# A change to a kernel

A Trainium2 kernel in raw Bass. Each change is traced through the code before it is run; then its result is given, and at the end why.

## The inputs

From the reference program:

~~~python
D_MODEL = 1024
BATCH = 1
SEQ = 256
DEPTH = 1
D_CONV = D_MODEL // 2
D_POOL = D_MODEL // 2
D_SC = D_MODEL // 2
CONV_A_K = 31
SC_K = 3
POOL_WINDOWS = (2, 4, 8, 16)
N_POOL_GROUPS = len(POOL_WINDOWS)
POOL_GROUP_DIM = D_POOL // N_POOL_GROUPS
POOL_OUT_DIM = D_MODEL // N_POOL_GROUPS
MAX_WINDOW = max(POOL_WINDOWS)
N_BRANCH = 3
PROJ_SPLITS = (D_CONV, 2 * D_CONV, 2 * D_CONV + D_POOL, 2 * D_CONV + D_POOL + D_SC,
               2 * D_CONV + D_POOL + 2 * D_SC, 2 * D_CONV + D_POOL + 3 * D_SC)
D_IN_PROJ = 2 * D_CONV + D_POOL + 3 * D_SC + N_BRANCH * D_MODEL
N_MEM = 256
XATTN_HEADS = 4
XATTN_HEAD_DIM = D_MODEL // XATTN_HEADS
MOE_GROUPS = 4
EXPERTS_PER_GROUP = 4
N_EXPERTS = MOE_GROUPS * EXPERTS_PER_GROUP
EXPERT_TOP_K = 2
D_EXPERT = D_MODEL // 4
EPS = 1e-6
DEPTH_2 = 2
N_MIXERS = 2
N_NSA_LAYERS = (DEPTH_2 + 1) // 2
N_DIFF_LAYERS = DEPTH_2 // 2
HEAD_DIM = 64
ROPE_DIM = HEAD_DIM // 4
ROPE_THETA = 500000.0
NSA_HEADS = D_MODEL // HEAD_DIM
def setup_inputs(seed=0):
    out = dict(first_inputs(seed))
    for name, value in second_inputs(seed + 1).items():
        if name != "x":
            out[name + "_2"] = value
    return out
def setup_inputs(seed=0):
    import zlib
    import numpy as np
    out = dict(_drawn_inputs(seed))
    spreads = {}
    factors = {'ln_a_g': 2.955,
     'ln_a_b': 2.871,
     'pool_scale': 4.573,
     'norm_x_g': 8.0,
     'norm_mem_g': 4.842,
     'b_rg': 8.0,
     'b_re': 8.0,
     'norm_f_g': 3.289,
     'ln_mix_g_2': 8.0,
     'ln_mlp_g_2': 2.886,
     'b_ada_2': 2.696,
     'nsa_b_gate_2': 8.0,
     'nsa_q_gain_2': 8.0,
     'nsa_k_gain_2': 8.0,
     'nsa_pe_k_2': 8.0,
     'nsa_pe_v_2': 3.385,
     'diff_q_gain_2': 8.0,
     'diff_k_gain_2': 8.0,
     'diff_lk1_2': 3.752,
     'diff_lq2_2': 8.0,
     'diff_lk2_2': 8.0,
     'diff_subln_g_2': 172.739}
    for name, (base, spread) in spreads.items():
        noise = np.random.default_rng([zlib.crc32(name.encode()), seed]).standard_normal(out[name].shape)
        drawn = base * np.exp(spread * noise) if base else spread * noise
        out[name] = __import__('jax').numpy.asarray(drawn.astype(out[name].dtype))
    for name, factor in factors.items():
        out[name] = (out[name] * factor).astype(out[name].dtype)
    return out
~~~

## The kernel

This version passes the check below. Parts that the changes do not touch are left out, as marked.

~~~python
from contextlib import ExitStack
import numpy as np
import concourse.bass as bass
from concourse import mybir
F32 = mybir.dt.float32
F32R = mybir.dt.float32r
BF16 = mybir.dt.bfloat16
I32 = mybir.dt.int32
ALU = mybir.AluOpType
ACT = mybir.ActivationFunctionType
AXX = mybir.AxisListType.X
P = 128
T = 256
D = 1024
KB = D // P
# ... lines 16 to 46 left out
def shape_constants():
    c = {}
    c["ident"] = np.eye(P, dtype=np.float32)
    c["ones"] = np.ones((P, P), np.float32)
# ... lines 51 to 91 left out
CONST = [("ident", P), ("ones", P), ("causal", P), ("rotate", P), ("halves", P), ("cmp_mask", 32),
# ... lines 93 to 98 left out
    src = {"mix_g": rows(a["norm_mix_g"][0]), "conv_b": rows(a["conv_a_b"][0]), "ln_g": rows(a["ln_a_g"][0]),
           "ln_b": rows(a["ln_a_b"][0]), "pool_s": rows(a["pool_scale"][0]), "x_g": rows(a["norm_x_g"][0]),
           "mem_g": rows(a["norm_mem_g"][0]), "ffn_g": rows(a["norm_ffn_g"][0]), "f_g": rows(a["norm_f_g"]),
           "mix2_g": a["ln_mix_g_2"].rearrange("l (b f) -> (l b) f", f=P),
           "mlp2_g": a["ln_mlp_g_2"].rearrange("l (b f) -> (l b) f", f=P),
           "conv_c": a["conv_c_w"][0].rearrange("k (b f) -> (k b) f", f=P), "cond": rows(a["c_2"][0]),
# ... lines 105 to 121 left out
class Turn:
# ... lines 123 to 125 left out
    def at(self, kind, n):
        return n if self.reg is None else self.reg * self.step[kind] + n
# ... lines 128 to 135 left out
def panel_plan(a):
# ... lines 137 to 154 left out
    add("w_o", [cols(a["w_o"][0], i * HID) for i in range(4)])
    add("x_q", [cols(a["w_xq"][0], i * HID) for i in range(4)])
    add("x_o", [cols(a["w_xo"][0], i * HID) for i in range(4)])
# ... lines 158 to 160 left out
    moe = [gate(0), up(0)]
    for e in range(EXPERTS - 1):
        moe += [gate(e + 1), up(e + 1), down(e)]
    add("moe", moe + [down(EXPERTS - 1)])
# ... lines 165 to 168 left out
    add("n_o", [cols(a["nsa_w_out_2"][0], i * HID) for i in range(4)])
# ... lines 170 to 180 left out
    add("d_o", [cols(a["diff_w_out_2"][0], i * HID) for i in range(4)])
    add("mlp1", mlp(1))
    return plan, first
def fill_plan():
    first, count, at = {}, {}, 0
    for name, n in (("x_t", 4), ("vecs", 1), ("mix_stat", 1), ("a_gate", 2), ("mem_t", 4), ("a_val", 2), ("mem_stat", 1),
                    ("c_x", 2), ("c_c", 2), ("c_b", 2), ("u_pool", 2), ("gates", 12), ("x_k", 4), ("ln_stat", 1), ("x_v", 2), ("lv_stat", 1),
                    ("x_v2", 2), ("c_out", 4), ("a_out", 4), ("pool_out", 4), ("w_o", 4), ("x_stat", 1),
                    ("x_q", 4), ("x_att", 2 * X_HEADS), ("x_o", 4), ("ffn_stat", 1), ("router", 1),
                    ("moe_head", 1), ("gate_rows", 8), ("moe_up0", 1), ("moe", 30), ("mod0", 1), ("f_stat", 1), ("n_stat", 1), ("n_q", 4),
                    ("n_kc", 1), ("n_vc", 1), ("n_ks", 1), ("n_vs", 1), ("n_kw", 1), ("n_vw", 1), ("n_gate", 1),
                    ("n_sums", 1), ("cmp_hid", 2), ("n_spread", 6), ("cmp_out", 1), ("n_rope", 4), ("cmp_stat", 1), ("n_rope2", 2),
                    ("cmp_score", 1), ("n_att_head", 4), ("cmp_turn", 2), ("n_att", 4 * HEADS - 4), ("n_o", 4), ("m0_stat", 1), ("mlp0", CHUNKS), ("mod1", 1),
                    ("d_stat", 1), ("d_q", 4), ("d_k", 4), ("d_sums", 1), ("d_v", 2), ("d_spread", 8),
                    ("d_v2", 1), ("d_rope", 4), ("d_v3", 1), ("d_rope2", 4), ("d_att", 3 * DIFF_HEADS), ("s_sums", 1), ("s_spread", 4), ("d_o", 4),
# ... lines 196 to 200 left out
def program(nc, a, out):
    plan, PN = panel_plan(a)
    FL, FL_N = fill_plan()
    ctx = ExitStack()
    with ctx:
# ... lines 206 to 208 left out
        NORMS = ("x", "ffn", "f", "n", "m0", "d", "m1")
        PER_NORM = {"squared": 4, "summed": 1, "scaled": 4, "hi": 4, "ready": 4}
        def shared(name):
# ... lines 212 to 214 left out
            before = [t for t in NORMS[:NORMS.index(tag)] if not (t == "f" and what in ("scaled", "hi", "ready"))]
            return "norm_" + what, PER_NORM[what] * len(before)
        def sig(name, n):
            return S(name), n + shared(name)[1]
        def S(name):
            name = shared(name)[0]
            if name not in sems:
                sems[name] = ctx.enter_context(nc.semaphore(name))
            return sems[name]
# ... lines 224 to 226 left out
        x_t = sb("x_t", [P, KB, T])
        h_hi = sb("h_hi", [P, KB, T], F32R)
        h_lo = sb("h_lo", [P, KB, T], F32R)
# ... lines 230 to 234 left out
        ident, ones = const["ident"], const["ones"]
# ... lines 236 to 241 left out
        norm = sb("norm", [P, 3, T])
# ... lines 243 to 245 left out
        router_w = sb("router_w", [P, KB, 20])
        router_b = sb("router_b", [P, 20])
        gate_w = sb("gate_w", [P, KB, 48])
        gate_b = sb("gate_b", [P, 48])
        lam_in = sb("lam_in", [P, 4, HD])
        mod = sb("mod", [P, 48])
        mod_g = sb("mod_g", [P, 16])
        gain2 = sb("gain2", [P, KB])
        cond = sb("cond", [P, KB])
# ... lines 255 to 257 left out
        def blk(i, n=1):
            return arena[:, i * T:(i + n) * T].rearrange("p (b t) -> p b t", b=n)
# ... lines 260 to 263 left out
        def bank(f):
            return ring[f % BANKS]
# ... lines 266 to 273 left out
        SQX, Q, X_P, X_PT = 40, 48, 0, 4
# ... lines 275 to 316 left out
        def moe_fill(e):
            return FL["moe_head"] if e == 0 else FL["moe"] + 2 * (e - 1)
        def up_fill(e):
            return FL["moe_up0"] if e == 0 else FL["moe"] + 2 * (e - 1) + 1
# ... lines 321 to 364 left out
        def drained_wait(eng, f):
            eng.wait_ge(S(f"drained{f % BANKS}"), f // BANKS + 1)
        block = ctx.enter_context(nc.Block())
        @block.sync
        def _(sp):
# ... lines 370 to 372 left out
            for name, per, source in (("gates", 4, gates_source), ("moe", 12, moe_source),
                                      ("mlp0", 8, mlp_source(0)), ("mlp1", 8, mlp_source(1))):
                head = {"gates": 0, "moe": 2, "mlp0": 1, "mlp1": 1}[name]
# ... lines 376 to 389 left out
        def _(pool):
# ... lines 391 to 401 left out
            for name, n in CONST:
                if name not in ("ident", "ones"):
# ... lines 404 to 461 left out
            pool.wait_ge(S("xo_ready"), 4)
            ada_loads(0)
            pool.wait_ge(S("no_ready"), 4)
# ... lines 465 to 467 left out
        def _(pe):
            turn = Turn()
            use = {"acc": 0}
            def mm(dst, lhs, rhs, start, stop, **kw):
                return nc.tensor.matmul(dst, lhs, rhs, start=start, stop=stop, **kw)
            def open_fill(f):
                if f >= BANKS:
                    pe.wait_ge(S(f"drained{f % BANKS}"), turn.at("bank", f // BANKS))
            def open_panel(p):
                pe.wait_ge(S("panel_split"), turn.at("panel", p + 1))
            def linear(p, f, nk, nb, hi, lo, ready=None, dst=None):
# ... lines 479 to 481 left out
                for b in range(nb):
                    if b % 2 == 0:
                        open_fill(f + b // 2)
                    o = bank(f + b // 2)[:, (b % 2) * T:(b % 2 + 1) * T]
                    for k in range(nk):
                        if ready and b == 0:
                            ready(k)
                        c = slice(b * P, (b + 1) * P)
                        mm(o, wh[:, k, c], hi(k), k == 0, False)
                        mm(o, wh[:, k, c], lo(k), False, False)
                        last = mm(o, wl[:, k, c], hi(k), False, k == nk - 1)
                last.then_inc(S("panel_done"), 1)
            def linear_rows(p, f, ready=None):
                open_panel(p)
                wh = w_hi[p % SPL][:].rearrange("p (k n) -> p k n", k=KB)
                wl = w_lo[p % SPL][:].rearrange("p (k n) -> p k n", k=KB)
                open_fill(f)
                for t in range(2):
                    o = bank(f)[:, t * T:(t + 1) * T]
                    for k in range(KB):
                        if ready and t == 0:
                            ready(k)
                        c = slice(t * P, (t + 1) * P)
                        mm(o, h_hi[:, k, c], wh[:, k, :], k == 0, False)
                        mm(o, h_hi[:, k, c], wl[:, k, :], False, False)
                        last = mm(o, h_lo[:, k, c], wh[:, k, :], False, k == KB - 1)
                last.then_inc(S("panel_done"), 1)
            def h_ready(sem):
                def ready(k):
# ... lines 511 to 520 stand in the diff
                for k in range(n):
                    if n < KB and k == 0:
                        pe.wait_ge(S(sem), 1)
                    elif n == KB and k % 2 == 0:
                        pe.wait_ge(*sig(sem, k // 2 + 1))
                    last = mm(bank(f)[:, 0:T], ones[:], src(k), k == 0, k == n - 1)
                last.then_inc(S(tag + "_summed"), 1)
            pe.wait_ge(S("ident_landed"), 16)
            def turn_rows(name, at0, sem):
                for i in range(4):
                    f = FL[name] + i
                    open_fill(f)
                    for b in range(2):
# ... lines 534 to 538 left out
            turn_rows("x_t", 0, "x_turned")
            pe.wait_ge(S("vecs_landed"), 16 * N_VEC_DMA)
            pe.wait_ge(S("gains_landed"), 16 * 2 * len(GAIN_ROWS))
            open_fill(FL["vecs"])
# ... lines 543 to 546 left out
            stats("mix", lambda k: blk(SQ + k)[:, 0], "mix_squared")
            full("a_gate", h_ready("mix_ready"))
            pe.wait_ge(S("mem_landed"), 16)
            turn_rows("mem_t", 2048, "mem_turned")
            full("a_val")
            stats("mem", lambda k: blk(SQ + k)[:, 0], "mem_squared")
            for name in ("c_x", "c_c", "c_b", "u_pool"):
                full(name)
            pe.wait_ge(S("consts_landed"), 16 * N_CONST_DMA)
            with pe.Fori(0, LOOP_TRIPS) as r:
                turn.reg, turn.step = r, {"panel": 4, "bank": 1}
                for j in range(4):
                    linear(PN["gates"] + j, FL["gates"] + j, KB, 2, lambda k: h_hi[:, k, :], lambda k: h_lo[:, k, :])
                turn.reg = None
            full("x_k", h_ready("mem_ready"))
            stats("ln", lambda k: blk(SIG, 4)[:, k], "conv_done", n=4)
            for i in range(4):
                linear_rows(PN["x_v"] + i, x_v_fill(i))
                if i == 1:
                    stats("lv", lambda k: blk(CX, 4)[:, k], "conv_squared", n=4)
# ... lines 567 to 569 left out
            pe.wait_ge(S("a_split"), 1)
            for i in range(2):
                linear(PN["a_out"] + i, FL["a_out"] + 2 * i, 4, 4, lambda k: h_hi[:, k, :], lambda k: h_lo[:, k, :])
            pe.wait_ge(S("p_split"), 1)
            p = PN["pool_out"]
            open_panel(p)
            for g in range(4):
                f = FL["pool_out"] + g
                open_fill(f)
                for b in range(2):
                    c = slice(g * 256 + b * P, g * 256 + (b + 1) * P)
                    o = bank(f)[:, b * T:(b + 1) * T]
                    mm(o, w_hi[p % SPL][:, c], h_hi[:, 4 + g, :], True, False)
# ... lines 583 to 590 stand in the diff
                open_fill(f)
                if h == 0:
                    for i in range(4):
                        drained_wait(pe, FL["x_q"] + i)
                for t in range(2):
                    for k in range(2):
                        last = mm(bank(f)[:, t * T:(t + 1) * T], blk(Q, 8)[:, 2 * h + k, t * P:(t + 1) * P],
                                  blk(KEYS, 8)[:, 2 * h + k, :], k == 0, k == 1)
                last.then_inc(S("x_scored"), 1)
            x_scores(0)
            x_scores(1)
            for h in range(X_HEADS):
                f = FL["x_att"] + t_fill(h, X_HEADS)
                open_fill(f)
# ... lines 605 to 608 left out
                                                   blk(X_P + 2 * (h % 2), 2)[:, t, m * P:(m + 1) * P], ident[:])
                last.then_inc(S("x_p_turned"), 1)
                if h + 2 < X_HEADS:
                    x_scores(h + 2)
                drained_wait(pe, f)
                vals = blk(VALS, 8).rearrange("p (t c) n -> p t (c n)", t=2)
                for d in range(2):
                    for m in range(2):
                        last = mm(acc[h][:, d * T:(d + 1) * T], vals[:, m, h * 256 + d * P:h * 256 + (d + 1) * P],
                                  blk(X_PT + 2 * (h % 2), 2)[:, m], m == 0, m == 1)
                last.then_inc(S("x_o_done"), 1)
            def pairs_ready(sem):
                def ready(k):
# ... lines 622 to 629 stand in the diff
            pe.wait_ge(S("small_landed"), 16 * N_SMALL_DMA)
            for t in range(2):
                for k in range(KB):
                    last = mm(bank(f)[:, t * 32:t * 32 + 20], blk(SQX, 8)[:, k, t * P:(t + 1) * P], router_w[:, k, :],
                              k == 0, k == KB - 1)
            last.then_inc(S("routed"), 1)
            ready = h_ready("ffn_ready")
            linear(PN["moe"], moe_fill(0), KB, 2, lambda k: h_hi[:, k, :], lambda k: h_lo[:, k, :], ready)
            pe.wait_ge(S("gates_made"), 1)
            for e in range(EXPERTS):
                f = FL["gate_rows"] + e // 2
                if e % 2 == 0:
                    open_fill(f)
                for t in range(2):
                    last = mm(bank(f)[:, (e % 2) * T + t * P:(e % 2) * T + (t + 1) * P],
# ... lines 645 to 647 left out
            linear(PN["moe"] + 1, up_fill(0), KB, 2, lambda k: h_hi[:, k, :], lambda k: h_lo[:, k, :])
            def open_sums():
                for k in range(4):
                    mm(acc[k][:], zero_b[:, 0:P], zero_b[:], True, False, skip_group_check=True)
            def down(p, slot, last_one=False):
# ... lines 653 to 655 left out
                for b in range(KB):
                    o = acc[b // 2][:, (b % 2) * T:(b % 2 + 1) * T]
                    c = slice(b * P, (b + 1) * P)
                    for k in range(2):
                        i = 2 * slot + k
                        mm(o, wh[:, k, c], e_hi[:, i, :], False, False, skip_group_check=True)
                        mm(o, wh[:, k, c], e_lo[:, i, :], False, False, skip_group_check=True)
                        last = mm(o, wl[:, k, c], e_hi[:, i, :], False, last_one and k == 1, skip_group_check=True)
                last.then_inc(S("panel_done"), 1)
            def expert_step(e):
                p = PN["moe"] + 2 + 3 * e
                for i in range(2):
                    linear(p + i, moe_fill(e + 1) + i, KB, 2, lambda k: h_hi[:, k, :], lambda k: h_lo[:, k, :])
# ... lines 669 to 679 left out
            down(PN["moe"] + 3 * EXPERTS - 1, (EXPERTS - 1) % 2, True)
            def modulation(l):
                f = FL[f"mod{l}"]
                open_fill(f)
                pe.wait_ge(S("ada_used"), 32 * (l + 1))
                for j in range(48):
                    last = mm(bank(f)[:, j:j + 1], flat(ADA, j * P, P), ones[:, 0:1], True, True)
                last.then_inc(S("mod_summed"), 1)
            modulation(0)
            stats("f", lambda k: blk(SQX, 8)[:, k], "f_squared")
            stats("n", lambda k: blk(SQ_N, 8)[:, k], "n_squared")
            full("n_q", h_ready("n_ready"))
            full("n_kc")
            full("n_vc")
            full("n_ks")
            linear_rows(PN["n_vs"], FL["n_vs"])
            full("n_kw")
            linear_rows(PN["n_vw"], FL["n_vw"])
            f = FL["n_gate"]
            open_fill(f)
            for t in range(2):
                for k in range(KB):
                    c = slice(t * P, (t + 1) * P)
                    mm(bank(f)[:, t * 48:(t + 1) * 48], h_hi[:, k, c].bitcast(F32), gate_w[:, k, :], k == 0, False)
                    last = mm(bank(f)[:, t * 48:(t + 1) * 48], h_lo[:, k, c].bitcast(F32), gate_w[:, k, :],
                              False, k == KB - 1)
            last.then_inc(S("n_gated"), 1)
            def row_sums(name, blocks, sq, sem, width=32, table="sum_rows"):
                f = FL[name]
                open_fill(f)
                for b in range(blocks):
                    sem(b)
                    last = mm(bank(f)[0:width, 0:T], const[table][:, b * width:(b + 1) * width], sq(b), b == 0,
# ... lines 713 to 720 left out
            for i, (z, w1, pe0) in enumerate(((Z_K, CK1, 96), (Z_V, CV1, 112))):
                f = FL["cmp_hid"] + i
                open_fill(f)
# ... lines 724 to 726 left out
                for j in range(16):
                    mm(bank(f)[:, 0:60], w[:, j, :], zv[:, :, 2 * j:2 * j + STRIDE * (NC - 1) + 1:STRIDE], j == 0, j == 15)
                for j in range(16):
                    last = mm(bank(f)[:, 60:61], w[:, j, :], vec[:, 2, pe0 + j:pe0 + j + 1], j == 0, j == 15)
                last.then_inc(S("cmp_hidden"), 1)
            def spread(name, pairs, sem, rows=32, table=None, width=P):
                tab = table
                pe.wait_ge(S(sem), 1)
                for j in range(pairs):
                    f = FL[name] + j
                    open_fill(f)
                    for i in range(2):
                        last = mm(bank(f)[:, i * T:(i + 1) * T], tab[0:rows, (2 * j + i) * P:(2 * j + i + 1) * P],
                                  norm[0:rows, 2, :], True, True)
                    last.then_inc(S("spread_" + name), 1)
            def rotate(name, j, src, sem):
                f = rope_fill(name, j)
                open_fill(f)
                pe.wait_ge(S(sem), j + 1)
                mm(bank(f)[:], const["rotate"][:], src, True, True).then_inc(S("rotated_" + name), 1)
# ... lines 747 to 749 left out
            open_fill(f)
            pe.wait_ge(S("cmp_silu"), 1)
            mm(bank(f)[:, 0:60], flat(CK2, 0, P), hid_k, True, True)
            for g in range(GROUPS):
                src = hid_v8[:, g].rearrange("p r n -> p (r n)")
                last = mm(bank(f)[:, 64 + g * HD:64 + (g + 1) * HD], src, flat(CK2, P, HD), True, True)
# ... lines 756 to 761 left out
            open_fill(f)
            pe.wait_ge(S("cmp_squared"), 1)
            mm(bank(f)[:, 0:60], const["halves"][:], k_sq, True, True).then_inc(S("summed_cmp"), 1)
# ... lines 765 to 769 left out
            open_fill(f)
            for t in range(2):
                w = HEADS * NC
                mm(bank(f)[:, t * w:(t + 1) * w], ident_b[:],
                   cmp_b[:, t * 16:t * 16 + NC].unsqueeze(1).to_broadcast([P, HEADS, NC]), True, False)
                for b in range(HEADS // 2):
                    last = mm(bank(f)[:, t * w + 2 * b * NC:t * w + 2 * (b + 1) * NC],
# ... lines 777 to 779 left out
            def pair_scores(f, q, keys):
                open_fill(f)
                for t, c0 in ((0, 0), (1, P)):
                    mm(bank(f)[:, c0:c0 + (t + 1) * P], q[:, t * P:(t + 1) * P], keys[:, 0:(t + 1) * P], True, False)
                    last = mm(bank(f)[:, c0 + t * P:c0 + (t + 1) * P], ident_b[:], causal_b[:], False, True)
# ... lines 785 to 790 left out
            def turn_pair(f, src):
                open_fill(f)
# ... lines 793 to 799 left out
            for t in range(2):
                f = FL["cmp_turn"] + t
                open_fill(f)
# ... lines 803 to 807 left out
                drained_wait(pe, FL["cmp_turn"] + t)
            for h in range(HEADS):
                pe.wait_ge(S("n_probs"), h + 1)
                turn_pair(n_t_fill(h), n_p(h, 0))
                turn_pair(n_t_fill(h) + 1, n_p(h, 1)).then_inc(S("n_turned"), 1)
                if h + 2 < HEADS:
                    n_scores(h + 2)
                o, b, g, i = (h % 2) * HD, h // 2, h // 4, h % 4
                for br in range(2):
                    drained_wait(pe, n_t_fill(h) + br)
                    v = blk((N_VS, N_VW)[br], 2)
                    dst = acc[h // 4][o:o + HD, (b % 2) * T:(b % 2 + 1) * T]
                    mm(dst, v[:, 0, g * HD:(g + 1) * HD], n_pt(h, br)[:, 0:T], br == 0, False)
# ... lines 821 to 830 stand in the diff
                    p = PN[name] + 1 + 2 * c
                    linear(p, FL[name] + c + 1, KB, 2, hi, lo)
                    pe.wait_ge(S("chunk_split"), turn.at("step", CHUNKS * l + c + 1))
                    down(p + 1, c % 2)
                open_sums()
                with pe.Fori(0, LOOP_TRIPS) as r:
                    turn.reg, turn.step = r, {"panel": 2 * LOOP_STEPS, "bank": 1, "step": LOOP_STEPS}
                    for c in range(LOOP_STEPS):
                        chunk_step(c)
                    turn.reg = None
                for c in range(LOOP_STEPS * LOOP_TRIPS, CHUNKS - 1):
                    chunk_step(c)
                pe.wait_ge(S("chunk_split"), CHUNKS * (l + 1))
# ... lines 844 to 846 left out
            stats("d", lambda k: blk(SQX, 8)[:, k], "d_squared")
            full("d_q", h_ready("d_ready"))
            full("d_k")
# ... lines 850 to 869 left out
            for h in range(DIFF_HEADS):
                pe.wait_ge(S("d_probs"), h + 1)
                turn_pair(d_t_fill(h), d_p(h, 0)).then_inc(S("d_turned"), 1)
                if h + 2 < DIFF_HEADS:
                    d_scores(h + 2)
                drained_wait(pe, d_t_fill(h))
                dst = acc[h // 2][:, (h % 2) * T:(h % 2 + 1) * T]
                v = vals[:, :, h * P:(h + 1) * P]
                mm(dst[:, 0:P], v[:, 0], d_pt(h)[:, 0:P], True, True)
                mm(dst[:, P:T], v[:, 0], d_pt(h)[:, P:T], True, False)
                mm(dst[:, P:T], v[:, 1], d_pt(h)[:, T:T + P], False, True).then_inc(S("d_o_done"), 1)
            def sq_s_ready(b):
                pe.wait_ge(S("s_squared"), b // 2 + 1)
# ... lines 883 to 889 stand in the diff
                f = FL["out_t"] + n
                open_fill(f)
                pe.wait_ge(S("mlp_added"), 4 + 2 * (c + 1))
                for j in range(4):
                    last = nc.tensor.transpose(bank(f)[:, j * P:(j + 1) * P], x_t[:, 4 * c + j, t * P:(t + 1) * P], ident[:])
                last.then_inc(S("out_turned"), 1)
        @block.scalar
        def _(act):
            turn = Turn()
            made = {"hi": 0}
            def func(dst, src, fn, **kw):
                return nc.scalar.activation(dst, src, fn, **kw)
            def ahead(p):
                while made["hi"] < min(p + SPL, LIMIT):
                    q = made["hi"]
                    r = q // RAW + 1
                    act.wait_ge(S(f"raw_landed{q % RAW}"), 16 * r if turn.reg is None
                                else turn.reg * (16 * turn.step["panel"] // RAW) + 16 * r)
                    if q >= SPL:
                        act.wait_ge(S("panel_done"), turn.at("panel", q - SPL + 1))
                    n = plan[q].shape[1] * plan[q].shape[2]
                    func(w_hi[q % SPL][:, 0:n], raw[q % RAW][:, 0:n], ACT.Copy).then_inc(S("hi_made"), 1)
                    made["hi"] += 1
            def take(name, i, dst, fn=ACT.Copy, src=None, **kw):
                p, f = PN[name] + i, FL[name] + i
# ... lines 915 to 922 stand in the diff
            def high_parts(tag, hh, src, shift=None):
                for j in range(KB // 2):
                    act.wait_ge(*sig(tag + "_scaled", j + 1))
                    if shift is None:
                        func(hh[:, 2 * j:2 * j + 2, :], src[:, 2 * j:2 * j + 2], ACT.Copy).then_inc(S(tag + "_hi"), 1)
                    else:
# ... lines 929 to 938 stand in the diff
            def root(tag, n=D):
                act.wait_ge(*sig(tag + "_summed", 1))
                root_of(FL[tag + "_stat"], n)
            act.dma_start(const["ones"][:], a["k_ones"]).then_inc(S("ones_landed"), 16)
            for i, (row, src) in enumerate(VEC_SOURCES(a)):
                part, at = divmod(row, P)
                act.dma_start(vec_in[at:at + src.shape[0], part, 0:src.shape[1]], src).then_inc(S("vecs_landed"), 16)
            act.wait_ge(S("ones_landed"), 16)
            act.wait_ge(S("pads"), 1)
            squares_of("mix", x_t[:], blk(SQ, 8), lambda j: drained_wait(act, FL["x_t"] + j))
            ahead(1 - SPL)
            root("mix")
            ahead(2 - SPL)
# ... lines 952 to 957 left out
            squares_of("mem", blk(MEM_T, 8), blk(SQ, 8), lambda j: drained_wait(act, FL["mem_t"] + j))
# ... lines 959 to 999 left out
            root("lv", 512)
            ahead(PN["x_v"] + 2)
            for b in range(4):
                act.wait_ge(S("ln_scaled"), b + 1)
                func(blk(CX, 4)[:, b], blk(SIG, 4)[:, b], ACT.Silu, bias=vcol("ln_b", b)).then_inc(S("a_silu"), 1)
            take_x_v(2)
            take_x_v(3)
            act.wait_ge(S("a_silu"), 4)
            func(h_hi[:, 0:4, :], blk(CX, 4), ACT.Copy).then_inc(S("a_hi"), 1)
            act.wait_ge(S("p_done"), 1)
            func(h_hi[:, 4:8, :], u_pad[:, :, 16:16 + T], ACT.Copy).then_inc(S("p_hi"), 1)
            ahead(PN["w_o"])
# ... lines 1012 to 1019 stand in the diff
            def x_exp(h):
                f = FL["x_att"] + s_fill(h, X_HEADS)
                act.wait_ge(S("x_max"), h + 1)
                for t in range(2):
                    last = func(blk(X_P + 2 * (h % 2), 2)[:, t], bank(f)[:, t * T:(t + 1) * T], ACT.Exp,
                                bias=stat[:, 4 * h + t:4 * h + t + 1], accum_out=stat[:, 4 * h + 2 + t:4 * h + 3 + t])
                last.then_inc(S(f"drained{f % BANKS}"), 1)
            def x_o_hi(h):
                act.wait_ge(S("x_o_done"), h + 1)
                func(h_hi[:, 2 * h:2 * h + 2, :].rearrange("p b t -> p (b t)"), acc[h][:], ACT.Copy).then_inc(S("xo_hi"), 1)
            x_exp(0)
            x_exp(1)
            for h in range(X_HEADS):
                f = FL["x_att"] + t_fill(h, X_HEADS)
                act.wait_ge(S("x_p_turned"), h + 1)
                if h >= 2:
                    act.wait_ge(S("x_o_done"), h - 1)
                func(blk(X_PT + 2 * (h % 2), 2), bank(f)[:], ACT.Copy).then_inc(S(f"drained{f % BANKS}"), 1)
                if h >= 1:
                    x_o_hi(h - 1)
# ... lines 1040 to 1047 stand in the diff
            func(route[:, :, 36:40], route[:, :, 32:36], ACT.Exp).then_inc(S("expert_exp"), 1)
            func(cond[:], vec[:, 0, VEC["cond"]:VEC["cond"] + KB], ACT.Silu).then_inc(S("cond_made"), 1)
            hid = lambda i: flat(HID_T, i * 512, 512)
            def expert_silu(e, p):
                f = moe_fill(e)
                act.wait_ge(S("panel_done"), turn.at("panel", p + 1))
                func(hid(e % 2), bank(f)[:], ACT.Silu).then_inc(S(f"drained{f % BANKS}"), 1)
            def expert_hi(e):
                act.wait_ge(S("act_made"), turn.at("step", e + 1))
                func(e_hi[:, 2 * (e % 2):2 * (e % 2) + 2, :].rearrange("p b t -> p (b t)"), hid(2 + e % 2), ACT.Copy)\
                    .then_inc(S("act_hi"), 1)
            def expert_step(e):
                p = PN["moe"] + 2 + 3 * e
# ... lines 1061 to 1065 left out
            expert_silu(0, PN["moe"])
            ahead(PN["moe"] + 1)
# ... lines 1068 to 1071 left out
            ahead(PN["moe"] + 2)
# ... lines 1073 to 1082 left out
            squares_of("f", x_t[:], blk(SQX, 8), lambda j: act.wait_ge(S("moe_added"), j + 1))
            for b in range(KB):
                last = func(blk(SQ_N, 8)[:, b], x_t[:, b, :], ACT.Square, scale=vcol("f_g", b))
# ... lines 1086 to 1098 left out
            func(norm[:, 1, :], norm[:, 0, :], ACT.Sqrt, bias=eps[:]).then_inc(S("n_root_made"), 1)
            high_parts("n", h_hi, blk(SQX, 8), lambda b: mod[:, b:b + 1])
# ... lines 1101 to 1105 left out
            act.wait_ge(*sig("n_ready", 4))
# ... lines 1107 to 1131 left out
            ahead(PN["n_o"])
# ... lines 1133 to 1181 left out
                func(pt_cmp[:, :, t * P:(t + 1) * P], bank(f)[:].rearrange("p (g t) -> p g t", g=4), ACT.Copy)\
                    .then_inc(S(f"drained{f % BANKS}"), 1)
            for h in range(HEADS):
                act.wait_ge(S("n_turned"), h + 1)
                if h >= 2:
                    act.wait_ge(S("n_o_done"), h - 1)
                for i in range(2):
                    f = n_t_fill(h) + i
                    func(n_pt(h, i), bank(f)[:, 0:3 * P], ACT.Copy).then_inc(S(f"drained{f % BANKS}"), 1)
                if h % 4 == 1 and h > 4:
                    out_hi(h // 4 - 1, "n_o_done", h - 1, "no_hi")
                if h + 2 < HEADS:
                    n_exp(h + 2)
# ... lines 1195 to 1202 stand in the diff
                    func(hid(c % 2), bank(f)[:], ACT.Relu).then_inc(S(f"drained{f % BANKS}"), 1)
                    ahead(p + 1)
                    act.wait_ge(S(f"drained{f % BANKS}"), turn.at("bank", f // BANKS + 1))
                    s = slice(2 * (c % 2), 2 * (c % 2) + 2)
                    func(e_hi[:, s, :].rearrange("p b t -> p (b t)"), hid(c % 2), ACT.Square).then_inc(S("chunk_hi"), 1)
                def chunk_step(c):
                    p = PN[name] + 1 + 2 * c
                    chunk_act(c + 1, p)
                    ahead(p + 2)
                chunk_act(0, PN[name])
                with act.Fori(0, LOOP_TRIPS) as r:
                    turn.reg, turn.step = r, {"panel": 2 * LOOP_STEPS, "bank": 1, "step": LOOP_STEPS}
                    for c in range(LOOP_STEPS):
# ... lines 1216 to 1220 left out
            mlp(0, "n_o")
# ... lines 1222 to 1226 left out
            norm_act("d", lambda j: act.wait_ge(S("mlp_added"), j + 1), shift=lambda b: mod[:, b:b + 1])
# ... lines 1228 to 1244 left out
            ahead(PN["d_o"])
# ... lines 1246 to 1248 left out
            def d_out(k):
# ... lines 1250 to 1252 left out
                func(blk(SQX + 2 * k, 2), o, ACT.Square).then_inc(S("s_squared"), 1)
# ... lines 1254 to 1270 left out
            mlp(1, "d_o")
        @block.vector
        def _(dve):
# ... lines 1274 to 1277 left out
            def ahead(p):
                while made["lo"] < min(p + SPL, LIMIT):
                    q = made["lo"]
                    dve.wait_ge(S("hi_made"), turn.at("panel", q + 1))
                    n = plan[q].shape[1] * plan[q].shape[2]
                    tt(w_lo[q % SPL][:, 0:n], raw[q % RAW][:, 0:n], w_hi[q % SPL][:, 0:n].bitcast(F32), ALU.subtract)\
                        .then_inc(S("panel_split"), 1)
                    made["lo"] += 1
# ... lines 1286 to 1291 left out
            def inverse(tag):
                drained_wait(dve, FL[tag + "_stat"])
                chain.did(nc.vector.reciprocal(norm[:, 2, :], norm[:, 1, :]))
            def scaled(tag, src, dst, gain, nb=KB):
                inverse(tag)
                chain.settle()
                for b in range(nb):
                    last = stt(dst(b), src(b), gain(b), norm[:, 2, :], ALU.mult, ALU.mult)
                    if b % 2:
                        last.then_inc(S(tag + "_scaled"), 1)
            def split_norm(tag, gain, shift=None, mid=SQX, row=None):
                if row is None:
# ... lines 1304 to 1306 left out
                def low(j):
                    dve.wait_ge(*sig(tag + "_hi", j + 1))
                    s = slice(2 * j, 2 * j + 2)
                    if shift is None:
                        last = tt(h_lo[:, s, :], blk(mid, 8)[:, s], h_hi[:, s, :].bitcast(F32), ALU.subtract)
                    else:
                        for b in (2 * j, 2 * j + 1):
                            last = stt(h_lo[:, b, :], blk(mid, 8)[:, b], shift(b), h_hi[:, b, :].bitcast(F32),
                                       ALU.add, ALU.subtract)
                    last.then_inc(S(tag + "_ready"), 1)
                for j in range(KB // 2):
                    for b in (2 * j, 2 * j + 1):
                        last = stt(blk(mid, 8)[:, b], x_t[:, b, :], gain(b), norm[:, row, :], ALU.mult, ALU.mult)
# ... lines 1320 to 1322 left out
                low(KB // 2 - 1)
            def lows(src, hi, lo, sem_hi, sem_ready, shift=None, nb=KB):
                for j in range(nb // 2):
                    s = slice(2 * j, 2 * j + 2)
                    dve.wait_ge(*sig(sem_hi, j + 1))
                    if shift is None:
                        tt(lo[:, s, :], src[:, s], hi[:, s, :].bitcast(F32), ALU.subtract).then_inc(S(sem_ready), 1)
                    else:
                        for b in (2 * j, 2 * j + 1):
                            last = stt(lo[:, b, :], src[:, b], shift(b), hi[:, b, :].bitcast(F32), ALU.add, ALU.subtract)
                        last.then_inc(S(sem_ready), 1)
            for i in range(4):
                f = FL["x_t"] + i
                dve.wait_ge(S("x_turned"), i + 1)
                drains(nc.vector.tensor_copy(x_t[:, 2 * i:2 * i + 2, :].rearrange("p b t -> p (b t)"), bank(f)[:]), f)
# ... lines 1338 to 1344 left out
            drained_wait(dve, FL["x_t"] + 3)
# ... lines 1346 to 1394 left out
            def add_tap(tap, r=None):
                for b in range(4):
                    chain.eng.wait_ge(chain.sem, turn.at("chain", chain.n - 3))
                    if r is None:
# ... lines 1399 to 1422 left out
            drains(ts(norm[:, 0, :], bank(f)[:, 0:T], 1.0 / 512, None, ALU.mult), f)
            drained_wait(dve, f)
            tt(y, y, norm[:, 0:1, :].to_broadcast([P, 4, T]), ALU.subtract).then_inc(S("conv_centred"), 1)
# ... lines 1426 to 1431 left out
            for b in range(4):
                stt(y[:, b], y[:, b], vcol("ln_g", b), norm[:, 2, :], ALU.mult, ALU.mult).then_inc(S("ln_scaled"), 1)
# ... lines 1434 to 1452 left out
            def merged_low(j):
                dve.wait_ge(S("merged_hi"), j + 1)
                s = slice(2 * j, 2 * j + 2)
                tt(h_lo[:, s, :], m[:, s], h_hi[:, s, :].bitcast(F32), ALU.subtract).then_inc(S("merged_ready"), 1)
# ... lines 1457 to 1470 left out
            ahead(PN["w_o"])
            def residual(name, scale=None, last_sem=None):
                for i in range(4):
                    f = FL[name] + i
                    done(name, i)
                    xs = x_t[:, 2 * i:2 * i + 2, :].rearrange("p b t -> p (b t)")
                    if scale is None:
                        drains(tt(xs, bank(f)[:], xs, ALU.add), f)
                    else:
                        for b in (2 * i, 2 * i + 1):
                            ins = stt(x_t[:, b, :], bank(f)[:, (b % 2) * T:(b % 2 + 1) * T], scale(b), x_t[:, b, :],
                                      ALU.mult, ALU.add)
                        drains(ins, f)
            residual("w_o")
            drained_wait(dve, FL["w_o"] + 3)
            split_norm("x", lambda b: vcol("x_g", b))
            ahead(PN["x_q"] + 3)
            ahead(PN["x_o"])
# ... lines 1489 to 1501 left out
            def x_o_lo(h):
                dve.wait_ge(S("xo_hi"), h + 1)
                tt(h_lo[:, 2 * h:2 * h + 2, :].rearrange("p b t -> p (b t)"), acc[h][:],
                   h_hi[:, 2 * h:2 * h + 2, :].rearrange("p b t -> p (b t)").bitcast(F32), ALU.subtract)\
                    .then_inc(S("xo_ready"), 1)
            x_max(0)
            x_max(1)
            x_norm(0)
            x_norm(1)
            for h in range(X_HEADS):
                if h + 2 < X_HEADS:
                    x_max(h + 2)
                if h >= 1:
                    x_o_lo(h - 1)
                if h + 2 < X_HEADS:
# ... lines 1517 to 1525 stand in the diff
            def over4(v):
                return v.to_broadcast([P, 2, 4])
            slot = const["slot_id"][:].unsqueeze(1).to_broadcast([P, 2, 4])
            def first_max(src, hot, m, c):
                step(nc.vector.tensor_reduce(m, src, AXX, ALU.max))
                step(tt(c, src, over4(m), ALU.is_lt))
                step(stt(c, c, 4.0, slot, ALU.mult, ALU.add))
                step(nc.vector.tensor_reduce(R(68, 1), c, AXX, ALU.min))
                step(tt(hot, slot, over4(R(68, 1)), ALU.is_equal))
            R = lambda i, n: route[:, :, i:i + n]
            dve.wait_ge(S("routed"), 1)
            dve.wait_ge(S("small_landed"), 16 * N_SMALL_DMA)
# ... lines 1538 to 1568 left out
            def ada(l, n):
                g = 32 * l + n
                land = g // 2 + 1
                dve.wait_ge(S(f"ada_landed{n % 2}"), 16 * land if turn.reg is None
# ... lines 1573 to 1577 left out
                s = cond[:, k:k + 1] if turn.reg is None else cond[:, bass.ds(turn.reg * 2 + k, 1)]
                stt(dst, flat(ADA_RAW, (n % 2) * ADA_W, ADA_W), s, dst, ALU.mult, ALU.add).then_inc(S("ada_used"), 1)
            def expert_act(e, p):
# ... lines 1581 to 1583 left out
                row = rows[:, e * T:(e + 1) * T] if turn.reg is None \
# ... lines 1585 to 1598 left out
            def expert_step(e):
                p = PN["moe"] + 2 + 3 * e
# ... lines 1601 to 1607 left out
            ahead(PN["moe"] + 1)
# ... lines 1609 to 1614 left out
            ahead(PN["moe"] + 2)
            expert_act(0, PN["moe"] + 1)
# ... lines 1617 to 1626 left out
            dve.wait_ge(S("panel_done"), PN["moe"] + 3 * EXPERTS)
            for k in range(4):
                xs = x_t[:, 2 * k:2 * k + 2, :].rearrange("p b t -> p (b t)")
                tt(xs, acc[k][:], xs, ALU.add).then_inc(S("moe_added"), 1)
            def modulation(l):
                f = FL[f"mod{l}"]
                dve.wait_ge(S("mod_summed"), l + 1)
                drains(tt(mod[:], bank(f)[:, 0:48], vec[:, 2, 48 * l:48 * l + 48], ALU.add), f)
                drained_wait(dve, f)
                for i, (sc, name) in enumerate(((8, "mix2_g"), (32, "mlp2_g"))):
                    g = vec[:, 0, VEC[name] + 8 * l:VEC[name] + 8 * l + 8]
                    chain.did(stt(mod_g[:, 8 * i:8 * i + 8], mod[:, sc:sc + 8], 1.0, g, ALU.add, ALU.mult))
# ... lines 1639 to 1643 left out
            dve.wait_ge(*sig("n_summed", 1))
            drains(stt(norm[:, 0, :], bank(f)[:, 0:T], 1.0 / D, norm[:, 2, :], ALU.mult, ALU.mult), f)
            drained_wait(dve, f)
            tt(norm[:, 0, :], norm[:, 0, :], norm[:, 2, :], ALU.mult).then_inc(S("n_mean"), 1)
            chain.did(tt(gain2[:], mod_g[:, 0:8], vec[:, 0, VEC["f_g"]:VEC["f_g"] + 8], ALU.mult))
            dve.wait_ge(S("n_root_made"), 1)
            step(nc.vector.reciprocal(norm[:, 0, :], norm[:, 1, :]))
            chain.did(tt(norm[:, 0, :], norm[:, 0, :], norm[:, 2, :], ALU.mult))
            split_norm("n", lambda b: gain2[:, b:b + 1], lambda b: mod[:, b:b + 1], row=0)
            for b in range(KB):
                last = stt(x_t[:, b, :], x_t[:, b, :], vcol("f_g", b), norm[:, 2, :], ALU.mult, ALU.mult)
# ... lines 1655 to 1657 left out
            ang, turns, t1 = norm[:, 0, :], norm[:, 1, :], norm[:, 2, :]
# ... lines 1659 to 1679 left out
            ahead(PN["n_o"])
# ... lines 1681 to 1694 left out
            nc.vector.reciprocal(norm[0:32, 2, :], norm[0:32, 1, :]).then_inc(S("n_inverse"), 1)
# ... lines 1696 to 1791 left out
            for h in range(HEADS):
# ... lines 1793 to 1795 left out
                if h % 4 == 1 and h > 4:
                    out_lo(h // 4 - 1, "no_hi", "no_ready")
            out_lo(3, "no_hi", "no_ready")
            residual("n_o", scale=lambda b: mod[:, 16 + b:17 + b])
            def mlp(l, before):
                name = f"mlp{l}"
                drained_wait(dve, FL[before] + 3)
                split_norm(f"m{l}", lambda b: mod_g[:, 8 + b:9 + b], lambda b: mod[:, 24 + b:25 + b])
# ... lines 1804 to 1839 left out
                for b in range(KB):
                    last = stt(x_t[:, b, :], acc[b // 2][:, (b % 2) * T:(b % 2 + 1) * T], mod[:, 40 + b:41 + b],
                               x_t[:, b, :], ALU.mult, ALU.add)
                    if b % 2:
                        last.then_inc(S("mlp_added"), 1)
            mlp(0, "n_o")
# ... lines 1846 to 1853 left out
            split_norm("d", lambda b: mod_g[:, b:b + 1], lambda b: mod[:, b:b + 1])
# ... lines 1855 to 1863 left out
            nc.vector.reciprocal(norm[0:32, 2, :], norm[0:32, 1, :]).then_inc(S("d_inverse"), 1)
# ... lines 1865 to 1875 left out
            ahead(PN["d_o"])
# ... lines 1877 to 1903 left out
            nc.vector.reciprocal(norm[0:8, 2, :], norm[0:8, 1, :]).then_inc(S("s_inverse"), 1)
# ... lines 1905 to 1909 left out
            lows(blk(D_Q, 8), h_hi, h_lo, "so_hi", "so_ready")
            residual("d_o", scale=lambda b: mod[:, 16 + b:17 + b])
            mlp(1, "d_o")
# ... lines 1913 to 1916 left out
INPUTS = ["x", "mem", "norm_mix_g", "w_in", "conv_a_w", "conv_a_b", "ln_a_g", "ln_a_b", "w_a_out", "w_pool_grp",
          "pool_scale", "conv_c_w", "w_c_out", "w_o", "norm_x_g", "norm_mem_g", "w_xq", "w_xkv", "w_xo", "norm_ffn_g",
# ... lines 1919 to 1939 left out
~~~

## The check

Each version is built for the chip and then run in the instruction-level simulator with its race detector on. The run must end, and the outputs must be finite and agree with the reference within bounds. A version can fail by a data race, a semaphore race, a deadlock, NaN or inf, wrong values, a read of memory that it has not written, or a refusal by the build. The simulator fills memory that was never written with NaN and refuses most reads of bytes that still belong to an earlier tile.

## Change 1, to the kernel above

~~~diff
--- before.py
+++ after.py
@@ -511,10 +511,23 @@
                     if k % 2 == 0:
                         pe.wait_ge(*sig(sem, k // 2 + 1))
                 return ready
-            def full(name, ready=None):
+            def full(name, ready=None, norm=None):
                 for i in range(FL_N[name]):
                     linear(PN[name] + i, FL[name] + i, KB, 2, lambda k: h_hi[:, k, :], lambda k: h_lo[:, k, :],
                            ready if i == 0 else None)
+                    if norm and i:
+                        stat_pair(norm, i - 1)
+                if norm:
+                    stat_pair(norm, FL_N[name] - 1)
+            def stat_pair(tag, j, src=lambda k: blk(SQX, 8)[:, k]):
+                f = FL[tag + "_stat"]
+                if j == 0:
+                    open_fill(f)
+                pe.wait_ge(*sig(tag + "_squared", j + 1))
+                for k in (2 * j, 2 * j + 1):
+                    last = mm(bank(f)[:, 0:T], ones[:], src(k), k == 0, k == KB - 1)
+                if j == KB // 2 - 1:
+                    last.then_inc(S(tag + "_summed"), 1)
             def stats(tag, src, sem, n=KB):
                 f = FL[tag + "_stat"]
                 open_fill(f)
@@ -583,8 +596,7 @@
                     mm(o, w_hi[p % SPL][:, c], h_lo[:, 4 + g, :], False, False)
                     last = mm(o, w_lo[p % SPL][:, c], h_hi[:, 4 + g, :], False, True)
             last.then_inc(S("panel_done"), 1)
-            full("w_o", h_ready("merged_ready"))
-            stats("x", lambda k: blk(SQX, 8)[:, k], "x_squared")
+            full("w_o", h_ready("merged_ready"), norm="x")
             full("x_q", h_ready("x_ready"))
             def x_scores(h):
                 f = FL["x_att"] + s_fill(h, X_HEADS)
@@ -622,8 +634,7 @@
                     if k % 2 == 0:
                         pe.wait_ge(*sig(sem, k // 2 + 1))
                 return ready
-            full("x_o", pairs_ready("xo_ready"))
-            stats("ffn", lambda k: blk(SQX, 8)[:, k], "ffn_squared")
+            full("x_o", pairs_ready("xo_ready"), norm="ffn")
             f = FL["router"]
             open_fill(f)
             pe.wait_ge(*sig("ffn_scaled", 4))
@@ -821,10 +832,9 @@
                     mm(dst[:, P:T], v[:, 1, g * HD:(g + 1) * HD], n_pt(h, br)[:, T:T + P], False, False)
                 mm(dst, blk(V_CMP)[32 * i:32 * i + NC, 0, g * HD:(g + 1) * HD], pt_cmp[32 * i:32 * i + NC, g, :], False, True)\
                     .then_inc(S("n_o_done"), 1)
-            full("n_o", pairs_ready("no_ready"))
+            full("n_o", pairs_ready("no_ready"), norm="m0")
             def mlp(l):
                 name = f"mlp{l}"
-                stats(f"m{l}", lambda k: blk(SQX, 8)[:, k], f"m{l}_squared")
                 hi, lo = (lambda k: h_hi[:, k, :]), (lambda k: h_lo[:, k, :])
                 linear(PN[name], FL[name], KB, 2, hi, lo, h_ready(f"m{l}_ready"))
                 def chunk_step(c):
@@ -883,7 +893,7 @@
             row_sums("s_sums", 8, lambda b: blk(SQX, 8)[:, b], sq_s_ready, width=8, table="sum_heads")
             pe.wait_ge(S("s_table_landed"), 16)
             spread("s_spread", 4, "s_inverse", rows=8, table=flat(D_HEADS, 0, 8 * P))
-            full("d_o", pairs_ready("so_ready"))
+            full("d_o", pairs_ready("so_ready"), norm="m1")
             mlp(1)
             for n in range(4):
                 c, t = divmod(n, 2)
@@ -915,8 +925,10 @@
                 ahead(p)
                 act.wait_ge(S("panel_done"), turn.at("panel", p + 1))
                 return func(dst, bank(f)[:] if src is None else src, fn, **kw).then_inc(S(f"drained{f % BANKS}"), 1)
-            def squares_of(tag, src, sq, ready):
+            def squares_of(tag, src, sq, ready, before=None):
                 for j in range(KB // 2):
+                    if before is not None and j < KB // 2:
+                        ahead(before + j)
                     ready(j)
                     func(sq[:, 2 * j:2 * j + 2], src[:, 2 * j:2 * j + 2], ACT.Square).then_inc(S(tag + "_squared"), 1)
                 func(note[:, 15:16], ones[:, 0:1], ACT.Sqrt)
@@ -929,10 +941,12 @@
                         for b in (2 * j, 2 * j + 1):
                             last = func(hh[:, b, :], src[:, b], ACT.Identity, bias=shift(b))
                         last.then_inc(S(tag + "_hi"), 1)
-            def norm_act(tag, ready, shift=None):
-                squares_of(tag, x_t[:], blk(SQX, 8), ready)
+            def norm_act(tag, ready, shift=None, before=None):
+                squares_of(tag, x_t[:], blk(SQX, 8), ready, before)
                 root(tag)
                 high_parts(tag, h_hi, blk(SQX, 8), shift)
+                if before is not None:
+                    ahead(before + KB // 2)
             def root_of(f, n, rows=P):
                 func(norm[0:rows, 1, :], bank(f)[0:rows, 0:T], ACT.Sqrt, scale=1.0 / n, bias=eps[0:rows])\
                     .then_inc(S(f"drained{f % BANKS}"), 1)
@@ -1012,8 +1026,7 @@
             for j in range(4):
                 act.wait_ge(S("merged"), j + 1)
                 func(h_hi[:, 2 * j:2 * j + 2, :], blk(MERGED, 8)[:, 2 * j:2 * j + 2], ACT.Copy).then_inc(S("merged_hi"), 1)
-            ahead(PN["x_q"])
-            norm_act("x", lambda j: drained_wait(act, FL["w_o"] + j))
+            norm_act("x", lambda j: drained_wait(act, FL["w_o"] + j), before=PN["w_o"])
             for i in range(4):
                 take("x_q", i, blk(Q, 8)[:, 2 * i:2 * i + 2], ACT.Copy, scale=(D // X_HEADS) ** -0.5)
             ahead(PN["x_o"])
@@ -1040,8 +1053,7 @@
                 if h + 2 < X_HEADS:
                     x_exp(h + 2)
             x_o_hi(X_HEADS - 1)
-            ahead(PN["moe"])
-            norm_act("ffn", lambda j: drained_wait(act, FL["x_o"] + j))
+            norm_act("ffn", lambda j: drained_wait(act, FL["x_o"] + j), before=PN["x_o"])
             act.wait_ge(S("group_logits"), 1)
             func(route[:, :, 24:28], route[:, :, 20:24], ACT.Exp).then_inc(S("group_exp"), 1)
             act.wait_ge(S("expert_logits"), 1)
@@ -1195,8 +1207,8 @@
             out_hi(3, "n_o_done", HEADS, "no_hi")
             def mlp(l, before, last_norm=False):
                 name = f"mlp{l}"
-                ahead(PN[name])
-                norm_act(f"m{l}", lambda j: drained_wait(act, FL[before] + j), shift=lambda b: mod[:, 24 + b:25 + b])
+                norm_act(f"m{l}", lambda j: drained_wait(act, FL[before] + j), shift=lambda b: mod[:, 24 + b:25 + b],
+                         before=PN[before])
                 def chunk_act(c, p):
                     f = FL[name] + c
                     act.wait_ge(S("panel_done"), turn.at("panel", p + 1))
@@ -1517,9 +1529,9 @@
                     x_norm(h + 2)
             x_o_lo(X_HEADS - 1)
             residual("x_o")
-            ahead(PN["moe"])
             drained_wait(dve, FL["x_o"] + 3)
             split_norm("ffn", lambda b: vcol("ffn_g", b))
+            ahead(PN["moe"])
             def step(ins):
                 chain.did(ins)
                 chain.settle()
~~~

### Trace

**Step 1. Hunks in order.**
- PE `full` gains `norm`. The new `stat_pair` touches `FL[tag+"_stat"]`, its ring bank, `norm_squared`, `*_summed` and the SQX blocks.
- PE `w_o`, `x_o`, `n_o` and `d_o` pass `norm=` "x", "ffn", "m0", "m1". The four matching `stats` calls go.
- ACT `squares_of` and `norm_act` gain `before`: `ahead(before+j)` ahead of each `ready(j)`, and `ahead(before+4)` after `high_parts`.
- ACT drops `ahead(PN["x_q"])`, `ahead(PN["moe"])` and `ahead(PN[name])` in front of those norms.
- DVE moves `ahead(PN["moe"])` behind `split_norm("ffn")`.

**Step 2. Names and Python.** The parameter `norm` of `full` hides the SBUF tile `norm`. Does `full` use the tile? Its body only calls `linear` and `stat_pair`, and `stat_pair` reads `ones` and `blk(SQX, 8)` and writes the bank. `stat_pair` is defined before the first call of `full`. Operands are the same as in `stats`: SBUF fp32 inputs and a PSUM output of 256 columns. Nothing illegal is added.

**Step 3. Ring bank.** The gates loop advances `"bank": 1` for four fills, so `BANKS` is 4. In `fill_plan`, `("w_o", 4), ("x_stat", 1)` are adjacent, as are `x_o`/`ffn_stat`, `n_o`/`m0_stat` and `d_o`/`m1_stat`. Let F = `FL["w_o"]`; the statistic is fill F+4, in the bank of fill F. Linears 2 and 3 use banks (F+2)%4 and (F+3)%4, so no other fill enters the statistic's bank while its group is open.

The Trainium skill's PSUM page says a first matmul clears the written bits over its whole bank and quadrants. The starts of linears 2 and 3 lie in other banks and leave the sum alone. Within the bank, start is at k=0 only and stop at k=7; pairs (0,1), (2,3), (4,5), (6,7) form one group.

**Step 4. Can PE overwrite fill F while DVE reads it?** `stat_pair(…, 0)` calls `open_fill(F+4)`, which waits `drained{F%4}` >= (F+4)//4. That value is fill F's drain, posted by the residual add. ACT reads the bank in `root_of` only after `_summed`, incremented by the last matmul of pair 3. While DVE drains F+1 to F+3, PE writes the statistic in F's bank, so no bank conflict arises. The next fill, F+5, again has its own drained wait.

**Step 5. Run for w_o.** Let p = `PN["w_o"]`.
- PE runs linear 0, linear 1, pair 0, linear 2, pair 1, linear 3, pair 2, pair 3.
- ACT, j=0: `ahead(p)` is already met by the earlier `ahead(PN["w_o"])`. It waits for drained F, which DVE gives after panel p, and squares pair 0.
- ACT, j=1: `ahead(p+1)` makes hi panel p+SPL after `panel_done` >= p+1. Linear 0 has finished, so this is met.
- ACT, j=2: the need is `panel_done` >= p+2. Linear 1 precedes pair 0 on PE, so this too is met without pair 1.
- ACT, j=3: the need is p+3, posted by linear 2. That stands behind pair 0 only, and square 0 is already posted.

Does PE starve for panels? With SPL=2 assumed, linear 2 needs panel p+2, whose hi part would then be made at j=1. Linear 3 needs p+3, which would be made at j=2 after square 1, which hangs on drained F+1, thus on linear 1. Pair 3 needs drained F+3, from linear 3, which precedes it. No cycle appears.

**Step 6. DVE's side.** The body of `done` is left out. Before the change, ACT waited for `panel_done` >= p+4 ahead of squaring. So DVE, after only `ahead(PN["w_o"])`, had to split all four panels through the residual unless SPL already covers them. A split request at index i of the form `ahead(p+i)` needs hi panel p+i+SPL-1, which ACT makes at j=i having needed only drained F+i-1. That order closes. A request one panel further would stall, but no printed line shows one.

**Step 7. After the last pair.** ACT passes `root` and then `high_parts`, waiting for `_scaled`. DVE's printed `split_norm` asks for no panel. For "x", `ahead(PN["x_q"] + 3)` already stands after `split_norm`; ACT supplies those panels by `ahead(before+4)` and the `take` calls. For "ffn", would `ahead(PN["moe"])` in its old place have stalled? With ACT at p+3 it would need hi of p+4+SPL-1, made only after `high_parts`, which needs DVE. The move to after `split_norm` removes that cycle. In DVE `mlp`, `drained_wait` leads straight to `split_norm`.

PE's first following linear needs a panel and `_ready`. DVE posts all `_ready` before `ahead(PN["moe"])`, and routing waits for PE's matmuls on scaled data. `group_logits` on ACT comes after its own `ahead`, so DVE gets its hi panels first.

**Step 8. Panel numbering.** `w_o`/`x_q` and `d_o`/`mlp1` are adjacent in `panel_plan`. Between `x_o` and `moe`, and after `n_o`, some lines are left out; whether an `add` stands there is not visible. If the lists are adjacent, `before+4` equals the old index, so the later `ahead` state is unchanged.

**Step 9. Squares are now written earlier: who still reads SQX?** The dropped `ahead` carried a wait on `panel_done` >= p+4. Now square j follows drained F+j, so panel p is already done. Linear 0 waits for every pair of `merged_ready`, `xo_ready`, `no_ready` or `so_ready`. DVE's merged lows are thus complete before the first square. Attention reads by PE are earlier in PE order, and the PE page says matmuls complete in program order. For m1, `row_sums` reads the SQX squares before `d_o`, so that read is finished too.

DVE overwrites SQX in `split_norm` only after the root, which needs `_summed`, incremented by the last reader.

**Step 10. h_hi and x_t.** Could `high_parts` overwrite `h_hi` under linear 3? It waits for `_scaled`, after the root and after `_summed`; linear 3 precedes that matmul, and drained F+3 also carries its `panel_done`. In `x_t`, square j reads blocks 2j and 2j+1 after their drain while DVE writes later blocks. For m0 the drain sits on the second block's instruction. DVE's queue is in order, and this is the wait that the residual already offers its readers.

**Step 11. Semaphores.** `sig(tag+"_squared", j+1)` gives base+1 to base+4 on `norm_squared`, the same thresholds as in `stats`, with ACT the only incrementer. `_summed` is still incremented once per norm. `drained{F%4}` receives DVE's drain of F and then ACT's of F+4, ordered through the squares and `_summed`.

**Step 12. Weighing.** Arithmetic and summation order are unchanged. The riskiest new access is PE writing fill F+4 in F's bank between linears, closed by `open_fill(f)` in `stat_pair`. The riskiest ordering is the panel handshake, closed by `ahead(before + j)` standing before `ready(j)` and by the moved DVE `ahead`. What remains is the unseen `done` and the unseen plan lines. The forecast is that the kernel passes.

Verdict before the run: it passes the check (chance of passing: 86 in 100).

### Result

The version passed the check. It also gave the right result on a Trainium2 chip.

## Why change 1 passed

A near version deadlocked:

~~~text
DeadlockException: Deadlock detected!
simulate(): machine quiescent with 10 timeline(s) still parked — deadlock:
  Core 0: ACT waits for DVE, DVE waits for ACT.
  The program has branches, so an instruction said to be still to come may never run.
  Core 0: ACT is stuck at I-9073 (Activation, kernel.py:911): norm_scaled (Sem152) is 4 and must be >= 5. DVE I-10917 (TensorScalarPtr, kernel.py:1331) would add 1, but comes 4 instructions after I-10911, where DVE is stuck; 19 more instructions would add to it.
[cut]
~~~

From that version to this one:

~~~diff
--- before.py
+++ after.py
@@ -1530,7 +1530,7 @@
             x_o_lo(X_HEADS - 1)
             residual("x_o")
-            ahead(PN["moe"])
             drained_wait(dve, FL["x_o"] + 3)
             split_norm("ffn", lambda b: vcol("ffn_g", b))
+            ahead(PN["moe"])
             def step(ins):
                 chain.did(ins)
~~~

The easiest place to break was the panel handshake at the "ffn" norm. From the code, `ahead(p)` splits up to panel p+SPL-1, and DVE's copy first waits for `hi_made`. With `before=PN["x_o"]`, ACT's last call before `root` and `high_parts` is `ahead(before + 3)`. The hi part that DVE's `ahead(PN["moe"])` wants is one panel further if `moe` follows `x_o` directly (lines left out). ACT makes it only in `ahead(before + KB // 2)`, after `high_parts`, which waits for `ffn_scaled`.

The passing version posts those increments in `split_norm("ffn", ...)` and only then runs `ahead(PN["moe"])`. The near version had the two in the other order. Its message has ACT stuck with `norm_scaled` at 4, needing >= 5. The "x" norm gave 4, so 5 is the first "ffn" pair. DVE was stuck at I-10911, ahead of I-10917, which would add it. The message does not print the condition of I-10911, but it says that DVE waits for ACT. The one line that was moved waits only for `hi_made`, which ACT increments, and moving it removed the fault.

The rule, from the code and shown by the message: until DVE has posted its own scaling, it must not wait for a panel that ACT makes only after that scaling. PSUM is kept by `open_fill(f)` in `stat_pair`, which waits for fill F's drain before fill F+4.

The trace in hindsight. The forecast was right. Step 7 decided it: it found that `ahead(PN["moe"])` in its old place "would need hi of p+4+SPL-1, made only after `high_parts`, which needs DVE". The near run stopped in that cycle. Step 5 took "With SPL=2" as an assumption, since SPL is not printed; its general counts (p+1, p+2, p+3) hold without it. Steps 6 and 8 rested on the left-out body of `done` and left-out plan lines. Step 3 also stated more than is printed: `fill_plan` is cut after `("d_o", 4)`, so that `m1_stat` follows it is not visible. The pass settles that `done` asks for no panel that closes a cycle, and that the handshake also closes for `n_o` and `d_o`. The chip result is separate from the simulator pass and agrees with it.

To carry over. When a producer's look-ahead is spread through a norm, find its last supply before it waits on the consumer, and check that the consumer asks for nothing further until it has posted what the producer awaits.
